# A change to a kernel

A Trainium2 kernel in Tile. Each change is traced through the code before it is run; then its result is given, and at the end why.

## The inputs

From the reference program:

~~~python
D_MODEL = 1024
BATCH = 1
SEQ = 256
DEPTH = 2
D_MIX = D_MODEL
SB_HEAD_DIM = 64
SB_HEADS = (D_MIX // 2) // SB_HEAD_DIM
SB_WIDTH = SB_HEADS * SB_HEAD_DIM
SB_BLOCK = 128
GLA_HEADS = 4
GLA_DV = (D_MIX // 2) // GLA_HEADS
GLA_DK = GLA_DV // 2
GLA_K_WIDTH = GLA_HEADS * GLA_DK
GLA_V_WIDTH = GLA_HEADS * GLA_DV
GLA_RANK = 16
GLA_GATE_NORM = 16.0
GLA_CHUNK = 64
D_IN_PROJ = 3 * SB_WIDTH + 2 * GLA_K_WIDTH + 2 * GLA_V_WIDTH + GLA_RANK
N_GROUPS = 4
EXPERTS_PER_GROUP = 8
TOP_K_IN_GROUP = 2
D_EXPERT = 256
N_MOD = 6
EPS = 1e-6
MIX_WIDTH = D_MODEL
LRU_WIDTH = MIX_WIDTH // 2
LRU_BLOCKS = 8
LRU_BLOCK_DIM = LRU_WIDTH // LRU_BLOCKS
CONV_WIDTH = 4
LRU_C = 8.0
N_HEADS = 8
HEAD_DIM = (MIX_WIDTH - LRU_WIDTH) // N_HEADS
N_KV = 2
Q_PER_KV = N_HEADS // N_KV
NSA_WIDTH = N_HEADS * HEAD_DIM
KV_WIDTH = N_KV * HEAD_DIM
N_BRANCHES = 3
CMP_BLOCK = 32
CMP_STRIDE = 16
SEL_BLOCK = 64
SEL_TOPN = 16
WINDOW = 512
Q_BLOCK = 128
FORCE_BONUS = 1e4
NEG = -1e30
PEER_HEADS = 8
def setup_inputs(seed=0):
    out = dict(first_inputs(seed))
    for name, value in second_inputs(seed + 1).items():
        if name != "x":
            out[name + "_2"] = value
    return out
def setup_inputs(seed=0):
    import zlib
    import numpy as np
    out = dict(_drawn_inputs(seed))
    spreads = {}
    factors = {'norm_mix': 2.733,
     'b_gk': 2.932,
     'q_gain': 8.0,
     'k_gain': 4.769,
     'gla_gain': 4.872,
     'b_router_grp': 11.707,
     'b_router_exp': 3.533,
     'lru_ba_2': 28.909,
     'lru_bx_2': 8.0,
     'cmp_pos_k_2': 30.392,
     'cmpk_b1_2': 48.414,
     'cmpk_b2_2': 64.0,
     'cmp_pos_v_2': 4.316,
     'cmpv_b1_2': 6.258,
     'cmpv_b2_2': 4.376,
     'gn_lru_g_2': 14.565,
     'gn_nsa_g_2': 15.355}
    for name, (base, spread) in spreads.items():
        noise = np.random.default_rng([zlib.crc32(name.encode()), seed]).standard_normal(out[name].shape)
        drawn = base * np.exp(spread * noise) if base else spread * noise
        out[name] = __import__('jax').numpy.asarray(drawn.astype(out[name].dtype))
    for name, factor in factors.items():
        out[name] = (out[name] * factor).astype(out[name].dtype)
    return out
~~~

## The kernel

This version passes the check below. Parts that the changes do not touch are left out, as marked.

~~~python
# ... lines 1 to 3 stand in the diff
import concourse.bass as bass
import concourse.tile as tile
from concourse import mybir
F32 = mybir.dt.float32
F32R = mybir.dt.float32r
F16 = mybir.dt.float16
BF16 = mybir.dt.bfloat16
I32 = mybir.dt.int32
U32 = mybir.dt.uint32
AF = mybir.ActivationFunctionType
ALU = mybir.AluOpType
PSUM = bass.MemoryType.PSUM
DRAM = bass.MemoryType.DRAM
P, T, D, KT, SL = 128, 256, 1024, 8, 64
BIG = 1.0e30
ALPHA = 4.0 ** 0.25
GATE = 4096.0
RAWM = 10
ON_PE = 3
ADA_PE = 3
NORM_AT = 10
class Blank:
    def __getattr__(s, name):
        return s
    def __call__(s, *a, **k):
        return s
    __getitem__ = __add__ = __radd__ = __gt__ = __call__
    def __enter__(s):
        return s
    def __exit__(s, *a):
        return False
class Order:
    def __init__(s):
        s.items, s.end, s.backs = [], 0, []
    def pop(s, srcs, kind, ahead=None):
        s.items.append((srcs, kind))
# ... lines 40 to 48 stand in the diff
        s.end = len(s.items)
# ... lines 50 to 61 stand in the diff
        assert s.at == s.end
# ... lines 63 to 93 stand in the diff
        h = p.tile([P, 1024], F32R, name="wh", tag="wh")
        l = p.tile([P, 1024], F32R, name="wl", tag="wl")
        s.count += 1
        if n < 0:
            a, b, c = (q.rearrange("p (k n) -> p k n", k=2)[:, :, :-n] for q in (t, h, l))
        else:
            a, b, c = (q[:, :n] for q in (t, h, l))
        if whole:
            engine.tensor_copy(b, a)
        else:
            nc.scalar.activation(b, a, AF.Copy)
        if engine is None:
# ... lines 106 to 111 stand in the diff
                s.issue(j, engine, whole)
    def pop(s, srcs, kind, ahead=None):
# ... lines 114 to 131 stand in the diff
        s.width, s.wait, s.live, s.part = width, [], [], 0.0
    def add(s, *gens):
        s.wait.extend(gens)
    def tick(s, rate=1.0):
        s.part += rate
        while s.part >= 1.0:
            s.part -= 1.0
            if s.wait and len(s.live) < s.width:
                s.live.append(s.wait.pop(0))
            for g in s.live[::-1]:
                if next(g, s) is s:
                    s.live.remove(g)
    def drain(s):
        while s.wait or s.live:
            s.tick()
        s.part = 0.0
class Fill:
    def __init__(s):
        s.todo, s.over = [], 0.0
    def add(s, cost, f):
        s.todo.append((cost, f))
    def steps(s, n, cost, gen):
        for _ in range(n):
            s.add(cost, lambda: next(gen, None))
    def run(s, us):
        spent = s.over
        while s.todo and spent < us:
            c, f = s.todo.pop(0)
            f()
            spent += c
        s.over = max(spent - us, 0.0) if s.todo else 0.0
        return spent
class Net:
    def __init__(s, tc, A, ctx):
        s.tc, s.nc, s.A, s.ctx = tc, tc.nc, A, ctx
        s.dry = isinstance(tc, Blank)
    def bank(s):
        return s.psum.tile([P, 512], F32, name="bank", tag="bank", bufs=4)
    def pair(s):
        return s.psum.tile([P, 2, 512], F32, name="pair", tag="pair", bufs=2)
    def split(s, src, h, l):
        s.nc.scalar.activation(h, src, AF.Copy)
        s.nc.vector.tensor_tensor(l, src, h.bitcast(F32), op=ALU.subtract)
    def mm3(s, out, lh, ll, rh, rl, start, stop):
        mm = s.nc.tensor.matmul
        return [mm(out, lhsT=lh, rhs=rh, start=start, stop=False, skip_group_check=True),
                mm(out, lhsT=lh, rhs=rl, start=False, stop=False, skip_group_check=True),
                mm(out, lhsT=ll, rhs=rh, start=False, stop=stop, skip_group_check=True)]
    def mm(s, out, lhsT, rhs, start=True, stop=True):
        s.nc.tensor.matmul(out, lhsT=lhsT, rhs=rhs, start=start, stop=stop, skip_group_check=True)
    def rsqrt(s, out, in_, scale, eps_tile):
        s.nc.scalar.activation(out, in_, AF.Ln, bias=eps_tile, scale=scale)
        s.nc.scalar.activation(out, out, AF.Exp, scale=-0.5)
    def open_x(s, src):
        s.xpool = s.tc.alloc_tile_pool(name="xpool", bufs=1, side="right", reuse_waits="tile")
        s.X = s.xpool.tile([P, 2, D], F32, name="X")
        s.nc.gpsimd.dma_start(s.X, src)
    def close_x(s, dst):
        for tt in range(2):
            s.nc.sync.dma_start(dst[:, tt], s.X[:, tt])
        s.xpool.release()
    def table(s, name):
        s.nc.scalar.preload_act_table_set(name)
    def setup(s):
        nc, tc, ctx = s.nc, s.tc, s.ctx
        s.const = ctx.enter_context(tc.tile_pool(name="const", bufs=1))
        s.psum = ctx.enter_context(tc.tile_pool(name="psum", bufs=1, space=PSUM))
        c = s.const
        def mk(shape, name, dt=F32):
            return c.tile(shape, dt, name=name)
        s.ident = mk([P, P], "ident")
        nc.gpsimd.memset(s.ident, 0.0)
        nc.gpsimd.affine_select(s.ident, s.ident, pattern=[[-1, P]], compare_op=ALU.not_equal, fill=1.0,
                                base=0, channel_multiplier=1)
        s.ones = mk([P, P], "ones")
        nc.vector.memset(s.ones, 1.0)
        s.eps6 = mk([P, 1], "eps6")
        nc.vector.memset(s.eps6, 1e-6)
        s.eps6x64 = mk([P, 1], "eps6x64")
        nc.vector.memset(s.eps6x64, 64e-6)
# ... lines 212 to 216 left out
    def chunk_fm(s, src, xh, xl, tick=None):
        acc = s.pair().rearrange("p b (m t) -> p b m t", m=2)
        for i in range(4):
            h, l = s.st.pop(*src(i))
# ... lines 221 to 231 left out
    def chunk_tm(s, src, xh, xl, n=512, tick=None):
        acc = s.pair()
        for i in range(4):
            h, l = s.st.pop(*src(i))
# ... lines 236 to 246 left out
    def setup1(s):
# ... lines 248 to 258 left out
        nc.gpsimd.affine_select(s.negtri, s.negtri, pattern=[[-1, P]], compare_op=ALU.is_ge, fill=0.0,
                                base=0, channel_multiplier=1)
# ... lines 261 to 264 left out
        nc.gpsimd.affine_select(s.causal, s.causal, pattern=[[1, P]], compare_op=ALU.is_gt, fill=0.0,
                                base=0, channel_multiplier=-1)
        s.sbbias = mk([P, 384], "sbbias")
        nc.gpsimd.memset(s.sbbias, 0.0)
        for o in (0, 256):
            nc.gpsimd.affine_select(s.sbbias[:, o:o + P], s.sbbias[:, o:o + P], pattern=[[1, P]],
                                    compare_op=ALU.is_gt, fill=-BIG, base=0, channel_multiplier=-1)
# ... lines 272 to 276 left out
        nc.gpsimd.affine_select(s.gmask, s.blk, pattern=[[1, P]], compare_op=ALU.is_ge, fill=0.0,
                                base=0, channel_multiplier=-1)
# ... lines 279 to 286 left out
        s.adas, s.reduces, s.modulated, s.updated = Side(1), Side(1), set(), set()
# ... lines 288 to 293 left out
    def w_ada(s, l, j, k):
        return [(lambda t: t, s.A["w_ada"][l, k * P:(k + 1) * P, j * D:(j + 1) * D])], "plain"
# ... lines 296 to 313 left out
    def ada_pe(s, l, j, n):
# ... lines 315 to 318 left out
        for k in range(n):
            t = s.st.pop(*s.w_ada(l, j, k))
# ... lines 321 to 325 left out
    def ada(s, l, j):
# ... lines 327 to 329 left out
        for k in range(first, KT):
            t = s.st.pop(*s.w_ada(l, j, k))
# ... lines 332 to 339 left out
        if j == 5:
            while l not in s.updated:
                yield
        s.reduces.add(s.ada_reduce(l, j, acc))
    def ada_start(s):
        nc = s.nc
        b = s.pair()
        accs = [s.c1.tile([P, D], F32, name="adaacc", tag="adaacc", bufs=2) for _ in range(2)]
        seen = set()
# ... lines 349 to 352 left out
        tiles = [(0, k) for k in range(8)] + [(1, k) for k in range(ON_PE, 8)]
        for k in range(ON_PE):
            tiles.insert(3 * k + 1, (1, k))
        for i, (j, k) in enumerate(tiles):
            t = s.st.pop(*s.w_ada(0, j, k))
# ... lines 358 to 380 left out
    def ada_reduce(s, l, j, acc):
        nc = s.nc
        for _ in range(2):
# ... lines 384 to 398 left out
    def modulate(s, *need):
        while not s.modulated >= set(need):
# ... lines 401 to 414 left out
    def transposes(s, xs):
        banks = [s.bank().rearrange("p (k t q) -> p k t q", k=2, t=2) for _ in range(4)]
# ... lines 417 to 425 left out
    def mixer1(s, l):
        nc, tc = s.nc, s.tc
        s.st.on_pool = 6
        with tc.tile_pool(name=f"mix1_{l}", bufs=1, reuse_waits="tile") as ph:
# ... lines 430 to 438 left out
            if l == 0:
                start = s.ada_start()
                next(start)
                banks = s.transposes(s.normed(ph))
                next(start)
                s.st.prepare(2, nc.gpsimd)
                next(start)
# ... lines 446 to 468 left out
            done = set()
# ... lines 470 to 476 left out
            heads.add(s.qk_norm(mk, chunk(s.chunk_fm, 1), s.col1(l, "k_gain"), s.eps6, 1.0 / 64, k, done))
            acc = chunk(s.chunk_tm, 2)
            nc.scalar.activation(v, acc, AF.Copy)
            heads.add(*(s.sb_head(sbt, h, q, k, v, oh, ol, done) for h in range(8)))
# ... lines 481 to 483 left out
            h16, l16 = (w[:, :128].rearrange("p (k n) -> p k n", k=8) for w in s.st.pop(*s.w_lr(l)))
# ... lines 485 to 503 left out
            heads.add(*(s.gla_head(mk, l, h, state, gq, gv, gr, oh, ol, done) for h in range(4)))
            acc = [s.pair(), s.pair()]
            for i in range(6):
                need = {2 * i, 2 * i + 1} if i < 4 else {4 + i}
                while not need <= done:
# ... lines 509 to 517 left out
            room = iter([four[:, i] for i in range(4)])
            then = s.gated_update(acc, s.gate, lambda: next(room))
            s.out_last("w_out", l, acc, oh, ol, then)
            next(then)
            s.updated.add(l)
    def qk_norm(s, mk, acc, gain, eps, scale, o, done=None):
# ... lines 524 to 534 left out
        if done is not None:
            done.add("k")
        yield
    def sb_head(s, sbt, h, q, k, v, oh, ol, done):
        nc = s.nc
        while "k" not in done:
# ... lines 541 to 545 left out
        e = next(sbt[0])
# ... lines 547 to 549 left out
        sp = next(sbt[1])
# ... lines 551 to 556 left out
        w = next(sbt[0])
# ... lines 558 to 565 left out
        done.add(h)
# ... lines 567 to 605 left out
    def gla_head(s, mk, l, h, state, gq, gv, gr, oh, ol, done):
# ... lines 607 to 642 left out
        done.add(8 + h)
        yield
    def out_step(s, name, l, k, acc, oh, ol):
        w = s.st.pop(*s.w_rows(name, l, k))
# ... lines 647 to 652 left out
    def out_last(s, name, l, acc, oh, ol, then=None):
        ws = [s.st.pop(*s.w_rows(name, l, k), ahead=a) for k, a in ((6, None), (7, 1))]
        s.in_parts(lambda tt, n: [q for k in (6, 7) for q in s.out_mm(k, ws[k - 6], tt, n, acc, oh, ol)], then)
    def in_parts(s, products, then):
        for tt in range(2):
            for n in range(2):
                mms = products(tt, n)
                if then is None:
# ... lines 661 to 664 left out
                read = next(then)
# ... lines 666 to 673 left out
    def setup_moe(s):
# ... lines 675 to 679 left out
        nc.gpsimd.iota(s.iota, pattern=[[1, 512]], base=0, channel_multiplier=0,
                       allow_small_or_imprecise_dtypes=True)
        s.pidx = mk([P, 1], "pidx")
        nc.gpsimd.iota(s.pidx, pattern=[[0, 1]], base=0, channel_multiplier=1,
                       allow_small_or_imprecise_dtypes=True)
        s.before = mk([P, P], "before", BF16)
# ... lines 686 to 698 left out
        s.halves, s.slot = mk([P, SL], "halves"), mk([P, 32], "slot")
        nc.gpsimd.tensor_tensor(s.halves, s.ident[:, 0:SL], s.ident[:, SL:P], op=ALU.add)
        nc.gpsimd.iota(s.slot, pattern=[[SL, 32]], base=0, channel_multiplier=1, allow_small_or_imprecise_dtypes=True)
        nc.gpsimd.iota(s.slot[SL:], pattern=[[SL, 32]], base=0, channel_multiplier=1,
# ... lines 703 to 745 left out
    def moe(s, l):
        nc, tc = s.nc, s.tc
        with tc.tile_pool(name=f"rawm_{l}", bufs=RAWM, reuse_waits="tile") as pr, \
                tc.tile_pool(name=f"moe_{l}", bufs=1, reuse_waits="tile") as pk:
            s.st.lend(pr, RAWM)
            def mkk(shape, name, dt=F32, bufs=1):
                return pk.tile(shape, dt, name=name, tag=name, bufs=bufs)
            with tc.tile_pool(name=f"moea_{l}", bufs=1, reuse_waits="tile") as pa:
                p = s.moe_plan(l, pa, mkk)
            with tc.tile_pool(name=f"moeb_{l}", bufs=1, reuse_waits="tile") as pb:
# ... lines 756 to 761 left out
    def moe_plan(s, l, ph, mkk):
# ... lines 763 to 779 left out
        def parts(tt):
# ... lines 781 to 794 left out
        parts(0)
        parts(1)
        s.st.prepare(4 + ADA_PE, nc.gpsimd)
# ... lines 798 to 802 left out
        more = s.ada_pe(l, 5, ADA_PE)
        next(more)
# ... lines 805 to 808 left out
        m, less, at = mk([P, 2, 32], "m", BF16), mk([P, 2, 32], "less", BF16), mk([P, 2, 2, 32], "at")
# ... lines 810 to 819 left out
        next(more)
        next(more)
        pos = mkk([P, 2, 2], "pos")
        nc.vector.tensor_tensor(at, oh, pb[:, 0:2, None, :].to_broadcast([P, 2, 2, 32]), op=ALU.mult)
        nc.vector.tensor_reduce(pos, at, axis=mybir.AxisListType.X, op=ALU.add)
# ... lines 825 to 862 left out
        next(weights)
        s.table("silu_and_others")
        for _ in sorted_half(0):
            pass
        rest = sorted_half(1)
        next(rest)
        gu = s.bank()
        s.gate_up(gu, hsel, 0, s.expert_weights(l, 0, 1))
        for _ in rest:
            pass
        second = s.pick(l, 1, hs, offi, mkk)
        s.gate_up(gu, hsel, 1, s.expert_weights(l, 0))
        next(weights)
        rank, ok, key = mkk([P, 2, 2], "rank"), mkk([P, 2, 2], "ok"), mkk([P, 2, 2], "key")
        nc.vector.tensor_tensor(at, oh, oc[:, 0, None, None, :].to_broadcast([P, 2, 2, 32]), op=ALU.mult)
        nc.vector.tensor_reduce(rank, at, axis=mybir.AxisListType.X, op=ALU.add)
# ... lines 879 to 881 left out
        e.tensor_scalar(key, ei, float(SL), 1.0, op0=ALU.mult, op1=ALU.add)
        e.tensor_tensor(key, key, rank, op=ALU.add)
        e.tensor_tensor(key, key, ok, op=ALU.mult)
        e.tensor_scalar(key, key, -1.0, None, op0=ALU.add)
# ... lines 886 to 895 left out
        return dict(wt=wt, rank=rank, key=key, ow=oh, oc=oc, offi=offi, hs=hs, gu=gu, hsel=second, more=more, late=late)
    def expert_weights(s, l, e, ahead=None):
        return lambda half, n: s.st.pop(*s.w_expert(("w_gate", "w_up")[n], l, e, half), ahead=ahead)
# ... lines 899 to 915 left out
    def gate_up(s, gu, hsel, half, w):
        for name in range(2):
            parts = [q.rearrange("p (k n) -> p k n", k=4) for q in w(half, name)]
            for kk in range(4):
                k = half * 4 + kk
                for i, q in enumerate(parts):
# ... lines 922 to 933 left out
    def expert_down(s, h, w, y):
        for k in range(2):
            parts = w(k)
            for n in range(2):
                for i, q in enumerate(parts):
# ... lines 939 to 946 left out
    def moe_experts(s, l, ph, mkk, p):
# ... lines 948 to 950 left out
        def weights_of_slots():
            ws, keys = mk([P, 32], "ws"), mk([P, 2, T], "keys")
            first, diag = mk([P, 4, P], "first"), mk([P, 512], "gs", bufs=2).rearrange("p (i n) -> p i n", i=4)
            for i in range(4):
# ... lines 955 to 958 left out
                nc.vector.tensor_scalar(diag[:, i], s.ident, p["key"][:, tt, c:c + 1], None, op0=ALU.mult)
# ... lines 960 to 970 left out
        def back(e):
            t, n = mk([P, T], "hot1"), s.slot[:, e:e + 1]
# ... lines 973 to 977 left out
        def add(e, tt, n):
            d = slice(n * 512, n * 512 + 512)
            mm = nc.tensor.matmul
            return [mm(acc[tt][:, n], lhsT=m[:, tt * 128:tt * 128 + 128], rhs=q[:, d], start=(e == 0 and i == 0),
                       stop=(e == 31 and i == 1), skip_group_check=True) for i, q in enumerate(y)]
        acc = [s.pair(), s.pair()]
        def down(e):
            def w(k):
                return s.st.pop(*s.w_expert_down(l, e, k))
# ... lines 987 to 1002 left out
        s.st.on_pool = 3
        for e in range(34):
# ... lines 1005 to 1013 left out
            if e == 2:
                ws, keys = next(slots)
                hot = back(0)
                next(hot)
# ... lines 1018 to 1021 left out
            if e == 1:
                slots = weights_of_slots()
                next(slots)
                next(p["more"])
            if e == 3:
                p["posi"], p["most"] = p["late"]()
            if e >= 2:
                m, y = next(hot), weighed(e - 2, yb)
# ... lines 1030 to 1032 left out
            if 2 <= e <= 32:
                hot = back(e - 1)
                next(hot)
# ... lines 1036 to 1044 left out
        next(then)
    def overflow(s, l, p, mkk):
# ... lines 1047 to 1049 left out
        with tc.tile_pool(name=f"over_{l}", bufs=1, reuse_waits="tile") as po:
            def mk(shape, name, dt=F32, bufs=1):
                return po.tile(shape, dt, name="o_" + name, tag="o_" + name, bufs=1)
            rows, more = mk([SL, 3, 32], "rows", I32), mk([P, 3, 32], "more", I32)
            for w in range(3):
                s.slot_rows(oc, SL * (w + 1), rows[:, w], mk)
                nc.vector.tensor_scalar(more[:, w], oc[:, 1], float(SL * (w + 1)), None, op0=ALU.is_gt)
# ... lines 1057 to 1064 left out
            def part(view, src):
                t = mk([P, 1024], "raw")
# ... lines 1067 to 1070 left out
            for w in range(3):
                with tc.For_i(0, 32) as e:
                    need = nc.values_load(more[0:1, w, bass.ds(e, 1)], min_val=0, max_val=1)
                    with tc.If(need > 0):
                        s.more_slots(l, w, e, offi, rows, hs, mk, mkk, part, engines, (wg, wu, wd))
            for tt in range(2):
                for c in range(2):
                    y = mk([P, 1024], "raw")
# ... lines 1079 to 1112 left out
    def setup2(s):
# ... lines 1114 to 1119 left out
        def late():
            s.pidx = mk([P, 1], "pidx2")
            nc.gpsimd.iota(s.pidx, pattern=[[0, 1]], base=0, channel_multiplier=1,
                           allow_small_or_imprecise_dtypes=True)
            s.iota = mk([P, P], "iota2")
            nc.gpsimd.iota(s.iota, pattern=[[1, P]], base=0, channel_multiplier=0,
# ... lines 1126 to 1129 left out
            yield from s.lru_consts(mk)
# ... lines 1131 to 1155 left out
    def attention_consts(s, mk):
# ... lines 1157 to 1159 left out
        nc.gpsimd.iota(nd[:, 0:128], pattern=[[1, 128]], base=0, channel_multiplier=-1,
                       allow_small_or_imprecise_dtypes=True)
        nc.gpsimd.iota(nd[:, 128:384], pattern=[[1, 256]], base=-128, channel_multiplier=-1,
# ... lines 1163 to 1169 left out
        nc.gpsimd.affine_select(s.bias[:, :, 0:128], s.bias[:, :, 0:128], pattern=[[0, 8], [-1, 128]],
                                compare_op=ALU.is_ge, fill=BIG, base=0, channel_multiplier=1)
        nc.gpsimd.affine_select(s.bias[:, :, 128:384], s.bias[:, :, 128:384], pattern=[[0, 8], [-1, 256]],
                                compare_op=ALU.is_ge, fill=BIG, base=128, channel_multiplier=1)
# ... lines 1174 to 1176 left out
        for tt in range(2):
            nc.gpsimd.iota(cd[:, tt], pattern=[[16, 16]], base=31 - 128 * tt, channel_multiplier=-1,
# ... lines 1179 to 1184 left out
        for tt in range(2):
            nc.gpsimd.affine_select(s.cbias[:, tt], s.cbias[:, tt], pattern=[[0, 4], [0, 2], [-16, 16]],
                                    compare_op=ALU.is_ge, fill=BIG, base=128 * tt - 31, channel_multiplier=1)
        s.cvalid = mk([P, 2], "cvalid")
        nc.gpsimd.memset(s.cvalid, 1.0)
        nc.gpsimd.affine_select(s.cvalid[:, 0:1], s.cvalid[:, 0:1], pattern=[[0, 1]], compare_op=ALU.is_ge,
                                fill=0.0, base=-31, channel_multiplier=1)
# ... lines 1192 to 1194 left out
        nc.gpsimd.affine_select(hm, hm, pattern=[[-32, 4], [-16, 2]], compare_op=ALU.is_ge, fill=0.0, base=0,
                                channel_multiplier=1)
        nc.gpsimd.affine_select(hm, hm, pattern=[[32, 4], [16, 2]], compare_op=ALU.is_ge, fill=0.0, base=15,
                                channel_multiplier=-1)
        yield
    def split_t(s, xs, mk, pool):
        nc = s.nc
        xh, xl = mk([P, 8, T], "xth", F32R), mk([P, 8, T], "xtl", F32R)
        def evac(kp, b):
            k = slice(2 * kp, 2 * kp + 2)
            if s.pend is None:
# ... lines 1206 to 1219 left out
    def affine_rows(s, name, l, rows):
        for k, q in enumerate("gb"):
            s.nc.sync.dma_start(rows[:, k], s.A[f"{name}_{q}_2"][l:l + 1, :].to_broadcast([P, D]))
            yield
    def affine_x(s, mk):
        if s.pend is None:
            return
        rows = mk([P, 2, D], "rows")
        yield from s.affine_rows(*s.pend, rows)
# ... lines 1229 to 1233 left out
    def mixer2(s, l, late=None):
        nc, tc = s.nc, s.tc
        s.st.on_pool = 2
        with tc.tile_pool(name=f"mix2_{l}", bufs=1, reuse_waits="tile") as ph:
# ... lines 1238 to 1243 left out
            lru, nsa, cmp, pre, done, st = Side(1), Side(4), Side(1), Side(2), set(), {}
            cmp.add(w["load"]())
# ... lines 1246 to 1260 left out
            lru.add(s.lru(l, mk, xb, w, oh, ol, done, st))
# ... lines 1262 to 1300 left out
            while "lru" not in done:
# ... lines 1302 to 1305 left out
            while nsa.wait or nsa.live:
# ... lines 1307 to 1309 left out
            next(last)
            s.out_step("w_out2", l, 3, acc, oh, ol)
            next(last)
# ... lines 1313 to 1317 left out
            s.st.prepare(2, nc.gpsimd, True)
            s.pend = "ln1", l
    def mixer2_weights(s, l, mk):
# ... lines 1321 to 1328 left out
        def load():
            for _ in range(3):
                yield
            ld(r["kp"][:, :, 2, 0:16], A["cmp_pos"][l])
            for m in (slice(0, 8), slice(8, 16)):
                ld(r["w1"][:, m], A["cmp_w1"][l][:, m])
                yield
            for j, n in enumerate("kv"):
                ld(r["w2"][j * 64:j * 64 + 64], A[f"cmp{n}_w2_2"][l])
            ld(r["brow"], A["b_row2"][l:l + 1, :].to_broadcast([P, 280]))
            ld(r["b2v"], A["cmpv_b2_2"][l:l + 1, :].to_broadcast([P, 64]))
            yield
            for t, name in zip(r["gates"], ("lru_wa_2", "lru_wx_2")):
                v = A[name][l].rearrange("(i two) d e -> two d i e", two=2)
                for o in range(2):
                    ld(t[o * 64:o * 64 + 64, :, o * 64:o * 64 + 64], v[o])
                yield
        r["load"] = load
        return r
    def residual_norm(s, acc, name, l, mk, rows=None):
# ... lines 1349 to 1354 left out
        def add(tt, n):
            read = nc.vector.scalar_tensor_tensor(x(tt, n), x(tt, n), ALPHA, acc[tt][:, n], op0=ALU.mult, op1=ALU.add,
                                                  accum_out=sums[tt][:, n:n + 1])
            if n == 0:
                nc.vector.tensor_scalar(m0[tt], sums[tt][:, 0:1], -2.0 / D, None, op0=ALU.mult)
            return read
# ... lines 1361 to 1368 left out
        def gain(tt):
            if rows is not None:
# ... lines 1371 to 1377 left out
        def apply(tt):
            if rows is not None:
# ... lines 1380 to 1420 left out
    def norm_t(s, l, y, oh, ol, mk):
# ... lines 1422 to 1429 left out
        b = [s.bank().rearrange("p (k t) -> p k t", k=2) for _ in range(2)]
# ... lines 1431 to 1440 left out
    def lru(s, l, mk, xb, w, oh, ol, done, st):
# ... lines 1442 to 1452 left out
        while not s.known:
            yield
        for o, wt, name in ((r, w["gates"][0], "ba"), (ig, w["gates"][1], "bx")):
# ... lines 1456 to 1463 left out
            if o is r:
# ... lines 1465 to 1487 left out
        while "gl" not in st:
            yield
        nc.vector.tensor_tensor(r, r, st["gl"], op=ALU.mult)
        yield from s.group_norm(l, r, oh, ol, mk)
        done.add("lru")
# ... lines 1493 to 1536 left out
    def compressed(s, mk, q, y, st):
# ... lines 1538 to 1554 left out
        while "gv" not in st:
# ... lines 1556 to 1575 left out
    def attend(s, mk, i, g, q, kk, y, st):
        nc = s.nc
        r, h = slice(g * 64, g * 64 + 64), g * 4 + i
        parts = (slice(0, 128), slice(128, 384))
        nm, sm = mk([P, 2, 2], "nm", bufs=4), mk([P, 2, 2], "sm", bufs=4)
        p = mk([P, 2, 384], "p", bufs=4)
        for tt in range(2):
# ... lines 1583 to 1585 left out
            for br in range(2):
                nc.vector.tensor_tensor_reduce(p[:, br, parts[tt]], z[:, br], s.bias[:, h, parts[tt]], 1.0, 3.0e38,
                                               ALU.add, ALU.min, nm[:, br, tt:tt + 1])
        for br in range(2):
            for tt in range(2):
                nc.scalar.activation(p[:, br, parts[tt]], p[:, br, parts[tt]], AF.Exp, bias=nm[:, br, tt:tt + 1],
# ... lines 1592 to 1594 left out
        for br in range(2):
# ... lines 1596 to 1600 left out
            pts.append(pt)
        yield
        while "vt" not in st:
# ... lines 1604 to 1620 left out
    def peer(s, l):
        nc, tc, A = s.nc, s.tc, s.A
        s.st.on_pool = 2
        with tc.tile_pool(name=f"peer_{l}", bufs=1, reuse_waits="tile") as pk:
            def mkk(shape, name, dt=F32, bufs=1):
                return pk.tile(shape, dt, name=name, tag=name, bufs=bufs)
            with tc.tile_pool(name=f"peert_{l}", bufs=1, reuse_waits="tile") as pt:
# ... lines 1628 to 1631 left out
            def up(e):
                h, w = s.st.pop(*s.w_u(l, e))
# ... lines 1634 to 1640 left out
            with tc.tile_pool(name=f"peera_{l}", bufs=1, reuse_waits="tile") as pa:
                fill = Fill()
                choice = s.peer_choice(l, pa, xh, xl, (eb[:, 0], eb[:, 1], gT), fill)
                next(choice)
                s.table("gelu_apprx_tanh_and_others")
                more = True
                while more or fill.todo:
                    if not more:
                        s.st.on_pool = 0
                    nc.scalar.activation(G[:, e], up(e), AF.Gelu_apprx_tanh)
                    e += 1
                    more = next(choice, 0) is None
                    fill.run(s.PEER_FILL[0 if more else 1])
            with tc.tile_pool(name=f"peerg_{l}", bufs=1, reuse_waits="tile") as pg:
# ... lines 1655 to 1658 left out
                while known < T or z is not None:
                    i += 1
                    if z is not None:
# ... lines 1662 to 1668 left out
                    late = gates.pop(0) if known < T and i > 1 else None
# ... lines 1670 to 1672 left out
                    if i < T // 4:
                        gates.append(s.peer_gates(pg, eb, gh, G, 4 * i))
                        next(gates[-1])
                    z = up(e) if e < P else None
                    if 0 < i <= T // 4:
                        next(gates[0])
                    if late:
                        next(late, None)
            with tc.tile_pool(name=f"peerw_{l}", bufs=1, reuse_waits="tile") as pw:
# ... lines 1682 to 1693 left out
                room = [mkk([P, 8, T], q, F32R).bitcast(F32).rearrange("p k t -> p (k t)")
                        .rearrange("p (k n) -> p k n", k=2) for q in ("xth", "xtl")]
                part, affine = weigh(0), Side(1)
                affine.add(s.affine_x(lambda *_: room[0]))
                if l == 1:
                    affine.add(s.affine_rows("ln2", l, room[1]))
                for e in range(P - 2):
                    w = s.st.pop(*s.w_rows("peer_v_2", l, e))
# ... lines 1702 to 1708 left out
                norm = s.residual_norm(acc, "ln2", l, mk, room[1] if l == 1 else None)
                ws = [(e, p, s.st.pop(*s.w_rows("peer_v_2", l, e), ahead=1))
                      for e, p in ((P - 2, part), (P - 1, weigh(P - 1)))]
                s.in_parts(lambda tt, n: [q for e, p, w in ws for q in down(e, p, w, tt, n)], norm)
                s.st.prepare(2, nc.gpsimd, True)
# ... lines 1714 to 1716 left out
    def top16(s, jobs):
        nc = s.nc
        for x, _, v, i in jobs:
# ... lines 1720 to 1732 left out
    def peer_choice(s, l, ph, xh, xl, dst, fill):
# ... lines 1734 to 1739 left out
        def scores(c, acc):
            qts = []
            for m2 in range(2):
                qt = mk([P, 2, T], "qt", bufs=2)
                nc.scalar.activation(qt, acc[:, 2 * m2:2 * m2 + 2], AF.Copy)
                qts.append(qt)
            yield
            for m2 in range(2):
# ... lines 1748 to 1753 left out
                def job(m2=m2, sc=sc):
                    j = c * 4 + m2 * 2
                    tmp = [mk([P, 256], "tmp16", bufs=2).rearrange("p (m n) -> p m n", m=2) for _ in range(2)]
                    yield from s.top16([(sc[:, tt, m], tmp[tt][:, m], val[:, tt, j + m], idx[:, tt, j + m])
# ... lines 1758 to 1773 left out
    def peer_tail(s, tt, mk, val, idx, dst, fill):
# ... lines 1775 to 1778 left out
        def cands(h0):
            cand, jobs = mk([P, 2, 16, 16], "sc", bufs=3), []
            for j in range(2):
# ... lines 1782 to 1784 left out
                jobs.append((cand[:, j].rearrange("p a b -> p (a b)"), mk([P, 256], "tmp16", bufs=2),
                             cv[:, h], ci[:, h]))
            yield
            yield from s.top16(jobs)
# ... lines 1789 to 1813 left out
        def found(half, h0):
            nc.vector.tensor_reduce(ex[half][:, h0:h0 + 2], state.pop((half, h0)), axis=mybir.AxisListType.X,
# ... lines 1816 to 1854 left out
def lay1(I):
# ... lines 1856 to 1858 left out
    for l in range(2):
# ... lines 1860 to 1862 left out
        parts = [col(I["norm_mix"][l]), col(I["norm_ffn"][l]), col(b[0]), col(b[1]), col(b[3]), col(b[4]),
                 col(I["b_gk"][l]), np.concatenate([I["q_gain"][l]] * 2)[:, None],
                 np.concatenate([I["k_gain"][l]] * 2)[:, None], I["gla_gain"][l][:, None]]
        cols.append(np.concatenate(parts, axis=1))
# ... lines 1867 to 1869 left out
def lay2(I):
# ... lines 1871 to 1873 left out
    for l in range(2):
# ... lines 1875 to 1878 left out
        rows.append(np.concatenate([b[1920:2048], b[2176:2328]]))
        x = I["w_in_2"][l]
        w.append(np.concatenate([x[:, :1024], x[:, 1024:1536][:, QPERM], x[:, 1536:1920], x[:, 2048:2176],
                                 x[:, 1920:2048], x[:, 2176:2328]], axis=1))
        cw = np.concatenate([col(I["conv_w_2"][l, j]) for j in range(4)], axis=1)
        parts = [col(fm), cw, col(I["conv_b_2"][l]), col(I["lru_ba_2"][l]), col(I["lru_bx_2"][l]),
# ... lines 1885 to 1887 left out
        parts += [col(I[n][l]) for n in ("ln1_g_2", "ln1_b_2", "ln2_g_2", "ln2_b_2")]
        cols.append(np.concatenate(parts, axis=1))
        pos.append(np.stack([I[n][l].reshape(16, P).T for n in ("cmp_pos_k_2", "cmp_pos_v_2")], axis=1))
        w1.append(np.stack([I[n][l].reshape(16, P, 64).transpose(1, 0, 2) for n in ("cmpk_w1_2", "cmpv_w1_2")], axis=2))
# ... lines 1892 to 1902 left out
def body(tc, A, out, order=None):
    with ExitStack() as ctx:
# ... lines 1905 to 1907 left out
        raw = ctx.enter_context(tc.tile_pool(name="raw", bufs=3))
        parts = ctx.enter_context(tc.tile_pool(name="parts", bufs=3))
        n.st = Order() if order is None else Stream(n, order, raw, 3, parts, 3, 2)
        ctx.enter_context(tc.manual_schedule())
        with tc.tile_pool(name="c1", bufs=1) as n.c1, tc.tile_pool(name="raw1", bufs=RAW1) as raw, \
                tc.tile_pool(name="parts1", bufs=PARTS1) as parts:
            n.st.widen(raw, RAW1, parts, PARTS1, 4)
# ... lines 1915 to 1920 left out
        with tc.tile_pool(name="c2", bufs=1) as n.c2:
# ... lines 1922 to 1931 left out
def kernel(**inputs):
    from concourse import bacc
    from concourse.bass_utils import run_bass_kernel_spmd
    I = {k: np.asarray(v) for k, v in inputs.items()}
# ... lines 1936 to 1943 left out
    order = body(Blank(), A, out)
# ... lines 1945 to 1948 left out
~~~

## The check

Each version is built for the chip and then run in the instruction-level simulator with its race detector on. The run must end, and the outputs must be finite and agree with the reference within bounds. A version can fail by a data race, a semaphore race, a deadlock, NaN or inf, wrong values, a read of memory that it has not written, or a refusal by the build. The simulator fills memory that was never written with NaN and refuses most reads of bytes that still belong to an earlier tile. Tile gives a tile its slot at its first write; tiles of one tag take their slots in the order in which the code first writes them, while other ready work may be reordered; a deadlock over slots is found when the kernel is built.

## Change 1, to the kernel above

~~~diff
--- before.py
+++ after.py
@@ -1,3 +1,4 @@
+from collections import deque
 from contextlib import ExitStack
 from itertools import cycle
 import numpy as np
@@ -40,9 +41,7 @@
         return Blank() if kind == "plain" else (Blank(), Blank())
     def widen(s, *pools):
         pass
-    prepare = lend = hold = keep = widen
-    def take(s, pool):
-        return Blank()
+    prepare = lend = widen
     def give_back(s):
         s.backs.append(len(s.items))
     def narrow(s, ahead):
@@ -50,12 +49,12 @@
 class Stream:
     def __init__(s, net, order, raw, nraw, parts, nparts, ahead):
         s.net, s.todo, s.end, s.backs = net, order.items, order.end, order.backs
-        s.free, s.used, s.kept = [(raw, len(s.todo))] * nraw, {}, (None, 0)
+        s.rooms, s.done = [(raw, nraw, len(s.todo), deque())], set()
         s.parts, s.base, s.more = [parts] * nparts, nparts, False
-        s.ahead, s.on_pool, s.stop = ahead, 0, len(s.todo)
+        s.ahead, s.on_pool = ahead, 0
         s.loaded, s.ready, s.at, s.next, s.count = {}, {}, 0, 0, 0
     def widen(s, raw, nraw, parts, nparts, ahead):
-        s.free += [(raw, s.end)] * nraw
+        s.rooms.insert(0, (raw, nraw, s.end, deque()))
         s.parts = s.parts + [parts] * nparts
         s.more, s.ahead = True, ahead
     def narrow(s, ahead):
@@ -63,31 +62,28 @@
         s.parts = s.parts[:s.base]
         s.more, s.ahead = False, ahead
     def lend(s, raw, n):
-        s.free += [(raw, s.backs[0])] * n
-    def keep(s, pool, n):
-        s.kept = pool, n
-        for q in s.free[:]:
-            if q[0] is pool and s.kept[1]:
-                s.free.remove(q)
-                s.kept = pool, s.kept[1] - 1
-    def take(s, pool):
-        assert s.kept == (pool, 0)
-        return pool.tile([P, 1024], F32, name="raw", tag="raw")
+        s.rooms.insert(0, (raw, n, s.backs[0], deque()))
     def give_back(s):
         assert s.at == s.backs.pop(0)
-    def hold(s, on):
-        s.stop = s.backs[0] if on else len(s.todo)
-    def load(s, i):
-        slot = min((q for q in s.free if q[1] > i), key=lambda q: q[1], default=None)
-        if slot is None:
+    def load(s):
+        i = s.next
+        for pool, n, end, held in s.rooms:
+            if i < end and (len(held) < n or held[0] in s.done):
+                break
+        else:
             return False
-        s.free.remove(slot)
-        s.used[i] = slot
-        t = slot[0].tile([P, 1024], F32, name="raw", tag="raw")
+        if len(held) == n:
+            held.popleft()
+        held.append(i)
+        t = pool.tile([P, 1024], F32, name="raw", tag="raw")
         for view, src in s.todo[i][0]:
             s.net.nc.sync.dma_start(view(t), src)
         s.loaded[i] = t
+        s.next += 1
         return True
+    def loads(s):
+        while s.next < len(s.todo) and s.load():
+            pass
     def issue(s, i, engine=None, whole=False):
         nc, t, n = s.net.nc, s.loaded.pop(i), s.todo[i][1]
         p = s.parts[s.count % (len(s.parts) if s.more and i < s.end else s.base)]
@@ -106,6 +102,7 @@
             engine = nc.gpsimd if s.on_pool and s.count % s.on_pool == 0 else nc.vector
         engine.tensor_tensor(c, a, b.bitcast(F32), op=ALU.subtract)
         s.ready[i] = (h, l)
+        s.done.add(i)
     def prepare(s, n, engine, whole=False):
         for j in range(s.at, min(s.next, s.at + n)):
             if j in s.loaded and s.todo[j][1] != "plain":
@@ -114,18 +111,14 @@
         i = s.at
         s.at += 1
         if i:
-            q = s.used.pop(i - 1)
-            if q[0] is s.kept[0] and s.kept[1]:
-                s.kept = q[0], s.kept[1] - 1
-            else:
-                s.free.append(q)
-        while s.next < s.stop and s.load(s.next):
-            s.next += 1
+            s.done.add(i - 1)
+        s.loads()
         if kind == "plain":
             return s.loaded.pop(i)
         for j in range(i, min(s.next, i + (s.ahead if ahead is None else ahead) + 1)):
             if j in s.loaded and s.todo[j][1] != "plain":
                 s.issue(j)
+        s.loads()
         return s.ready.pop(i)
 class Side:
     def __init__(s, width):
~~~

### Trace

**Step 1. The hunks in order.**
- Hunk 1 imports `deque`.
- Hunk 2, in `Order`: `prepare = lend = widen` stays; `hold`, `keep` and `take` go.
- - Hunk 3, `Stream.__init__` and `widen`: the list `free`, the map `used`, and `kept` and `stop` become `rooms`, tuples (pool, count, end index, deque), plus a set `done`.
- Hunk 4: `lend` inserts a room; `keep`, `take`, `hold` go; `load` picks a room and advances `s.next` itself; `loads` is new. Touched: raw tiles, tag "raw", and their DMAs on `nc.sync`.
- Hunk 5: `issue` ends with `s.done.add(i)`.
- Hunk 6: `pop` marks i-1 done, loads, issues, and loads again.

No PSUM bank, explicit semaphore or shape changes. The parts pools keep their indexing.

**Step 2. Names.** `deque` is imported before use. Does anything still read `free`, `used`, `kept` or `stop`? The hunks cover old lines 50 to 61, 63 to 93, 106 to 111 and 114 to 131, and the rest of `Stream` is printed; no reader remains there. Does any caller use `hold`, `keep` or `take`? The printed callers are `lend`, `prepare`, `widen` and `pop`. In `overflow`, where a borrowed raw tile would be natural, `part` makes its own with `mk([P, 1024], "raw")` from pool `over_{l}`. Many lines of `moe` and `overflow` are left out, so an unseen call cannot be excluded; the printed ones show none.

**Step 3. Room choice by hand.** At the start `rooms` is [(base, 3, len(todo), empty)]. `widen` puts (raw1, RAW1, s.end) in front, and `lend` puts (rawm, 10, backs[0]) in front of that. The old code took the free slot with the smallest end above i. The list order gives the same preference, because backs[0] does not lie after `s.end` and `s.end` does not exceed the todo length. An expired room fails `i < end` and is passed over.

First trips: `s.next` = 0, raw1 has `len(held)` 0 < RAW1, so a tile is made and 0 is appended. After RAW1 loads `held[0]` = 0 is not in `done`, and the loop moves to base for three more. Then the `for ... else` returns False. `loads` stops, since `s.load()` is false, so it cannot spin. On success `s.next += 1` runs exactly once, and `pop` no longer increments it, so there is no double count.

**Step 4. Can `pop(i)` find item i unloaded?** That would be a KeyError at `s.loaded.pop(i)` or `s.ready.pop(i)`. Suppose `s.next == i` on entry. Every held index is then below i. Each of those was popped earlier, and each later `pop` ran `s.done.add(i - 1)`, including the present one, so all are in `done`. The base room's end is len(todo) > i, so at least that room accepts. Item i is loaded in the first `s.loads()`. For a split item the range begins at j = i, so `issue(i)` runs unless `prepare` or an earlier `pop` already did it, in which case `ready` holds it. The lookup holds.

**Step 5. Is a raw tile replaced while a reader is still to be emitted?** This is the new risk: a slot is now given up at `issue`, before the item is popped.

For a split item, `issue` takes `t` out of `loaded`. Its readers are the copy into `b` (`engine.tensor_copy(b, a)` or the scalar activation) and `engine.tensor_tensor(c, a, b.bitcast(F32), op=ALU.subtract)`. The add to `done` follows both, and what is kept is `s.ready[i] = (h, l)`, tiles of the parts pool. No reference to `t` survives. The replacement DMA is emitted behind both readers, and Tile orders the write after the accesses it recorded.

Middle trip on base alone, with 3, 4, 5 held and `ahead` 2: `pop(3)` issues 3, 4 and 5, the second `s.loads()` sees `held[0]` = 3 in `done`, pops it and loads 6, then 7 and 8. Each waits on the readers of 3, 4 and 5, all already emitted. That closes for split items.

**Step 6. Plain items.** A plain item is never issued: both guards test `!= "plain"`. It enters `done` only through `done.add(i - 1)` at the next pop. The old code returned that slot at the same point and loaded at once, so the moment of reuse is no earlier. In `ada_pe` and `ada` the consuming lines after `t = s.st.pop(...)` are left out; this change does not shift their deadline.

**Step 7. Out-of-order completion within one room.** Suppose a room holds 10 (split, done), 11 (plain, not done), 12 (split, done). The load takes 10's place, then `held[0]` = 11 blocks the room although 12 is done. That is conservative. Also, the (n+1)-th tile is made only when the first of the n has no further readers. At most n unfinished tiles ever exist in a pool, so Tile never needs an occupied slot whose reader comes later in the code. The slot deadlock does not arise here.

**Step 8. Queue order.** More loads now sit on the sync queue earlier, and each may wait for a copy or subtraction. Could a later sync DMA, such as `affine_rows`, be needed by the very readers waited on? Those readers precede the load in emission order under `tc.manual_schedule()`. They need their own raw data, loaded earlier, and a parts slot whose earlier users stand earlier too. Every edge points backwards, so no cycle forms. The Trainium skill's DMA page says completion is not FIFO per issuing engine, and that completion semaphores give the order; Tile supplies those waits, and the code relies on no queue order between a load and its reader.

**Step 9. Pool lifetimes.** A tile from `rawm_l` must not be made after that pool closes. Its room needs i < backs[0] as read at `lend`; `give_back` asserts `s.at == s.backs.pop(0)`, so all such items have been popped by then and `s.next` is at or past that index. Later indices fail `i < end`. At the second layer `backs[0]` is the next entry, since the first was popped. `narrow` likewise asserts `s.at == s.end`, so raw1 gets nothing afterwards. Where `give_back` is called is left out; the change does not touch it.

**Step 10. `prepare`.** It issues and marks done but does not load; the next `pop` does. Its engines read `t` before `done.add`. The dry run still records the same items: `Order.prepare` is a no-op and `pop` still appends, so indices agree.

**Step 11. Weighing.** No printed line yields a race, a missing load or a slot cycle. The riskiest new access is the DMA into a raw slot right after an ahead-of-time split; `s.ready[i] = (h, l)` followed by `s.done.add(i)`, with both reads of `t` emitted before, closes it. What remains is an unseen caller of a removed method, which would stop the build. The forecast is a pass.

Verdict before the run: it passes the check (chance of passing: 91 in 100).

### Result

The version deadlocked.

~~~text
DeadlockException: Deadlock detected!
Tile wh_12091 (needed by I-12093, InstActivation from kernel.py::100) is waiting for a slot of tag 'wh' (without tag= or offset=, a tile's tag is its name) of pool 'parts' (bufs=3); all of that tag's slots are held by wh_12030, wh_12040, wh_12081.
Tile raw_12095 (needed by I-12096, InstDMACopy from kernel.py::80) is waiting for a slot of tag 'raw' (without tag= or offset=, a tile's tag is its name) of pool 'raw' (bufs=3); all of that tag's slots are held by raw_12034, raw_12044, raw_12085.
If the tiles on a line above must be live at the same time, raise bufs= for their tag or give some of them another tag.
  line 1938, in kernel: with tile.TileContext(nc) as tc:
~~~

## Trying a fix

`wh_12091` wants a slot of `parts` (3 bufs, held by `wh_12030`, `wh_12040`, `wh_12081`); `raw_12095` wants one of `raw`, held by `raw_12034`, `raw_12044`, `raw_12085`. Likely place: the last pops below `s.end`, with `ahead` 4. They split `s.end` to `s.end + 3`, all in base parts because `i < s.end` fails. The fourth waits for item `s.end`, whose consumer comes after `narrow`; I-12093 cannot run, so `raw_12034` stays held. Formerly unpopped items kept the three raw slots, so `s.next` stopped at `s.end + 3`, excluding that split. `s.done.add(i)` in `issue`, with the second `s.loads()`, removed this bound. A repair can bound splits by parts slots, not loads; early raw reuse can stay. `prepare` has the same unguarded bound.

~~~diff
--- before.py
+++ after.py
@@ -104,6 +104,8 @@
         s.ready[i] = (h, l)
         s.done.add(i)
+    def limit(s, j):
+        return min(s.next, j, s.end + s.base if s.more else len(s.todo))
     def prepare(s, n, engine, whole=False):
-        for j in range(s.at, min(s.next, s.at + n)):
+        for j in range(s.at, s.limit(s.at + n)):
             if j in s.loaded and s.todo[j][1] != "plain":
                 s.issue(j, engine, whole)
@@ -116,5 +118,5 @@
         if kind == "plain":
             return s.loaded.pop(i)
-        for j in range(i, min(s.next, i + (s.ahead if ahead is None else ahead) + 1)):
+        for j in range(i, s.limit(i + (s.ahead if ahead is None else ahead) + 1)):
             if j in s.loaded and s.todo[j][1] != "plain":
                 s.issue(j)
~~~

While `s.more` holds, at most `s.base`, three, items from `s.end` on are split, so the fourth waits until `narrow` and the consumption of item `s.end`. `raw_12095` is then not requested early either. The popped item is always below `s.end` in that phase, so its own split remains inside the limit. The rotation of `s.count` is unchanged. The residual risk is another unprinted pop order that relied on the old load bound, or a raw room blocked by its oldest item. Chance of passing: 84 in 100.

The patched version passed the check.

The pass bears out the boundary as the place; that items `s.end` to `s.end + 2` are the three holders of `wh` rests on left-out lines. The patch cures the fault for the check and was not run on a chip. It gives up only the fourth early split past `s.end` and the load that would follow it. The cap goes by index: it does not count base slots still held by items below `s.end`. The cap in `prepare` was not tested alone.

## Why change 1 failed

The deciding rule, from the code and the deadlock rule of the check: a split that waits for a `wh` slot must not hold up the last reader of the tile that it replaces. That is sure where this reader is emitted before the split; a reader emitted later must be able to run while the split waits, and the deadlock shows that here it could not. A split made ahead is read after its own pop, so the safe bound is as many unread splits as its pool has slots. Before the change the raw slots, returned at the next `pop`, supplied that limit at the boundary.

On a chip. The build stops while the instructions are being ordered, so no program exists and nothing reaches a chip.

The trace in hindsight. Step 8 went wrong: "a parts slot whose earlier users stand earlier too" and "Every edge points backwards". For a split made ahead, the readers of the old occupant come only after that occupant's own pop, so the edge can point forwards.

Step 5 ran its middle trip "on base alone" with `ahead` 2, where three splits fit three slots. It never tried the value 4 from `widen` against `s.more and i < s.end`. Step 1's "The parts pools keep their indexing" was true, but hid that the raw count had been bounding those pools. Step 7 bounds unfinished raw tiles only; `wh` and `wl` stay in use after `done`, so its conclusion that the slot deadlock does not arise was false for them.

Running the last four pops below `s.end` with four ahead, three base raw slots and three base parts slots would have shown the fourth split. Step 11 said that no printed line yields a slot cycle, which was false, and looked for the remaining risk in an unseen caller of a removed method; the bound was missing in the printed `Stream`.

To carry over. When a change frees an input slot at the time of splitting instead of at consumption, recount the output slots that the old input limit bounded. Do so at the widest look-ahead, across the index where the pool choice narrows.
